# A change to a kernel

A Trainium2 kernel in Tile. Each change is traced through the code before it is run; then its result is given, and at the end why.

## The inputs

From the reference program:

~~~python
D_MODEL = 1024
BATCH = 1
SEQ = 512
DEPTH = 1
HEAD_DIM = 64
MIX_WIDTH = D_MODEL
ATTN_WIDTH = MIX_WIDTH // 2
FOURIER_WIDTH = MIX_WIDTH - ATTN_WIDTH
N_FOURIER_GROUPS = FOURIER_WIDTH // HEAD_DIM
N_Q_HEADS = ATTN_WIDTH // HEAD_DIM
Q_PER_KV = 4
N_KV_HEADS = N_Q_HEADS // Q_PER_KV
KV_WIDTH = N_KV_HEADS * HEAD_DIM
IN_PROJ_WIDTH = FOURIER_WIDTH + ATTN_WIDTH + 2 * KV_WIDTH
WINDOW = 128
BLOCK = 128
N_BUCKETS = 32
MAX_DISTANCE = 128
N_EXPERTS = 16
CAPACITY_FACTOR = 2
D_EXPERT = 1024
N_ADA = 6
EPS = 1e-6
DEPTH_2 = 2
BLOCK_Q = 128
NORM_EPS = 1e-6
MLA_HEADS = 8
MLA_Q_RANK = 256
MLA_KV_RANK = 128
MLA_NOPE = 64
MLA_ROPE = 32
MLA_V = 64
ROPE_BASE = 10000.0
DIFF_HEADS = 4
DIFF_QK = 64
DIFF_V = 2 * DIFF_QK
DIL_CONFIGS = ((128, 1), (512, 4), (2048, 16))
DIL_GROUPS = len(DIL_CONFIGS)
DIL_HEADS_PER_GROUP = 4
SB_HEADS = 4
D_FF = 2816
CONV_WIDTH = 3
EVEN_IN = sum(EVEN_SPLITS)
EVEN_OUT = MLA_HEADS * MLA_V + DIFF_HEADS * DIFF_V
SB_QKV = SB_HEADS * HEAD_DIM
def setup_inputs(seed=0):
    out = dict(first_inputs(seed))
    for name, value in second_inputs(seed + 1).items():
        if name != "x":
            out[name + "_2"] = value
    return out
def setup_inputs(seed=0):
    import zlib
    import numpy as np
    out = dict(_drawn_inputs(seed))
    spreads = {}
    factors = {'norm_mix_g': 8.0,
     'norm_ffn_g': 5.161,
     'b_fourier': 2.827,
     'q_norm_g': 8.0,
     'k_norm_g': 8.0,
     'sink': 8.0,
     'ev_cq_g_2': 6.716,
     'ev_ckv_g_2': 3.635,
     'ev_lam_k2_2': 34.176,
     'ffn_conv_b_2': 16.749,
     'ev_lam_q1_2': 8.0,
     'ev_lam_k1_2': 8.0,
     'ev_lam_q2_2': 5.296,
     'ev_subln_g_2': 8.0,
     'ev_post_g_2': 6.221,
     'od_pre_g_2': 5.303,
     'od_post_g_2': 6.708,
     'ffn_pre_g_2': 3.275,
     'ffn_post_g_2': 4.685}
    for name, (base, spread) in spreads.items():
        noise = np.random.default_rng([zlib.crc32(name.encode()), seed]).standard_normal(out[name].shape)
        drawn = base * np.exp(spread * noise) if base else spread * noise
        out[name] = __import__('jax').numpy.asarray(drawn.astype(out[name].dtype))
    for name, factor in factors.items():
        out[name] = (out[name] * factor).astype(out[name].dtype)
    return out
~~~

## The kernel

This version passes the check below. Parts that the changes do not touch are left out, as marked.

~~~python
import math
from contextlib import ExitStack
import numpy as np
import concourse.bass as bass
import concourse.tile as tile
from concourse import mybir
F32 = mybir.dt.float32
F32R = mybir.dt.float32r
BF16 = mybir.dt.bfloat16
I32 = mybir.dt.int32
U32 = mybir.dt.uint32
AF = mybir.ActivationFunctionType
OP = mybir.AluOpType
AX = mybir.AxisListType
PSUM = bass.MemoryType.PSUM
DRAM = bass.MemoryType.DRAM
S = 512
D = 1024
EPS = 1e-6
NEG = -1e30
NE = 16
CAP = 64
DFF = 2816
# ... lines 24 to 35 stand in the diff
    k = w.shape[0] // 128
    return w[:, cols].reshape(k, 128, -1, 128).transpose(1, 2, 0, 3).reshape(128, -1)
def _m(w, k0, kn, n0, nn):
    return w[k0 * 128:(k0 + kn) * 128, n0:n0 + nn].reshape(kn, 128, nn).transpose(1, 0, 2).reshape(128, -1)
def _moe_order():
    o = [("g", 0), ("u", 0)]
    for e in range(NE):
        if e + 1 < NE:
            o.append(("g", e + 1))
        o.append(("d", e))
        if e + 1 < NE:
# ... lines 47 to 49 left out
def weight_chunks(phase):
# ... lines 51 to 53 left out
    if phase == "A":
# ... lines 55 to 73 left out
        for j in range(2):
            add("u", 2048, lambda z, j=j: _s(z["w_in"][0], slice(j * 256, j * 256 + 256)))
# ... lines 76 to 78 left out
        orow = np.array(list(range(512)) + [512 + (kv * 4 + r) * 64 + d for r in range(4) for kv in range(2)
                                            for d in range(64)])
        for half in range(2):
            for h in range(2):
                add("o", 2048, lambda z, h=h, half=half: _m(z["w_out"][0][orow], 4 * h, 4, half * 512, 512))
                if half:
# ... lines 85 to 90 left out
    if phase == "C":
# ... lines 92 to 94 left out
        for j in range(4):
            cols = np.array(list(range(416 + j * 128, 544 + j * 128)) + list(range(928 + j * 128, 1056 + j * 128)))
# ... lines 97 to 99 left out
        uq = np.array([h * 96 + c for h in range(8) for c in (list(range(96)) + list(range(80, 96)) + list(range(64, 80)))])
# ... lines 101 to 104 left out
        for half in range(2):
            for h in range(2):
                add("o", 2048, lambda z, h=h, half=half: _m(z["ev_w_out_2"][0], 4 * h, 4, half * 512, 512))
    if phase in "DF":
        l = "DF".index(phase)
        for a, b in SEGS:
            for j in range(a, b):
                cols = np.array(list(range(j * 128, j * 128 + 128)) + list(range(DFF + j * 128, DFF + j * 128 + 128)))
                add("up", 2048, lambda z, cols=cols, l=l: _s(z["ffn_w_up_2"][l], cols))
            for half in range(2):
                for k0 in range(a, b, 4):
                    kn = min(4, b - k0)
                    add("down", kn * 512,
                        lambda z, k0=k0, kn=kn, half=half, l=l: _m(z["ffn_w_down_2"][l], k0, kn, half * 512, 512))
    if phase == "E":
        w = "od_w_in_2"
        def qk(q0, k0):
            cols = np.array(list(range(q0, q0 + 128)) + list(range(k0, k0 + 128)))
            add("qk", 2048, lambda z, cols=cols: _s(z[w][0], cols))
        seen = set()
        for st in ODD:
# ... lines 126 to 130 left out
            elif st not in seen:
                seen.add(st)
                if st[0] == "s":
                    qk(2304 + i * 128, 2560 + i * 128)
                else:
                    for g in range(3):
                        qk(g * 256 + i * 128, 768 + g * 256 + i * 128)
        for half in range(2):
            add("o", 2048, lambda z, half=half: _m(z["od_w_out_2"][0], 0, 4, half * 512, 512))
# ... lines 140 to 171 left out
def constants():
# ... lines 173 to 189 left out
    half, mexact = 16, 8
    n = np.abs(rel)
    nf = np.maximum(n, 1).astype(f)
    large = mexact + (np.log(nf / f(mexact)) / f(math.log(128 / mexact)) * f(half - mexact)).astype(np.int32)
    large = np.minimum(large, half - 1)
    bucket = np.where(rel > 0, half, 0) + np.where(n < mexact, n, large)
# ... lines 196 to 221 left out
    pm = np.zeros((128, 4, 4, 128))
    for i in range(4):
        for q in range(128):
            pm[q, i, q % 4, 32 * i + q // 4] = 1.0
    c["perm"] = pm.reshape(128, -1)
    c["permt"] = pm.transpose(3, 1, 2, 0).reshape(128, -1)
    c["iota"] = np.broadcast_to(np.arange(512, dtype=f), (128, 512))
    return {n: np.ascontiguousarray(v, dtype=f) for n, v in c.items()}
class Kernel:
    def __init__(self, tc, ap, out, ctx, phases="ABCDEF", taps=None):
# ... lines 232 to 234 left out
        self.chunks = [(ph, n, w) for ph in phases for n, w, _ in weight_chunks(ph)]
# ... lines 236 to 243 left out
        self.sp = pool("sp", 4)
        self.nrm = pool("nrm", 2)
        self.ps = pool("ps", 1, space=PSUM)
# ... lines 247 to 271 left out
        return self.ps.tile([128, 512], F32, name="mm", tag="mm", bufs=4)
    def tp(self):
        return self.ps.tile([128, 512], F32, name="tp", tag="tp", bufs=2)
    def av(self):
        return self.ps.tile([128, 512], F32, name="av", tag="av", bufs=2)
# ... lines 277 to 330 left out
        mm(ps, a[0], b[0], start=start, stop=False)
        mm(ps, a[0], b[1], start=False, stop=False)
        mm(ps, a[1], b[0], start=False, stop=stop)
    def split(self, hi, lo, src):
        self.nc.scalar.copy(hi, src)
        self.nc.vector.tensor_tensor(lo, src, hi.bitcast(F32), op=OP.subtract)
    def rstd(self, ssq, n, dim, add=None):
        nc, sp = self.nc, self.sp
        v, y, t = (sp.tile([128, n], F32, name="rs_" + a, tag=f"rs_{a}{n}", bufs=4 if n < 8 else 1) for a in "vyt")
        add = self.eps if add is None else add
        nc.scalar.activation(y, ssq, AF.Ln, scale=1.0 / dim, bias=add)
        nc.vector.tensor_scalar(v, ssq, 1.0 / dim, add, op0=OP.mult, op1=OP.add)
        nc.scalar.activation(y, y, AF.Exp, scale=-0.5)
# ... lines 344 to 365 left out
    def transpose_split(self, rows, c, hT, bank=None, diag=None):
# ... lines 367 to 389 left out
        nc, sp = self.nc, self.sp
# ... lines 391 to 394 left out
        self.nc.scalar.activation(v, ssq, AF.Identity, scale=1.0 / D, bias=self.eps)
# ... lines 396 to 398 left out
    def proj_s(self, hT, w, ps, kn=8):
# ... lines 400 to 406 left out
    def proj_m(self, lhs, name, chunks, tot, cols, evac, residue=False, banks=None, tail=0, fill=None, hook=None, scale=None, lag=1):
# ... lines 408 to 442 left out
    def pool(self, es, name, bufs=1, **k):
        return es.enter_context(self.tc.tile_pool(name=name, bufs=bufs, reuse_waits="tile", **k))
    def phase_a(self, moe, pre):
        nc, tc, sp = self.nc, self.tc, self.sp
        with ExitStack() as es:
# ... lines 448 to 458 left out
            rows = {"g1": g1, "g2": moe.tile([128, D], F32, name="row_g2")}
# ... lines 460 to 559 left out
            pm = self.av()
# ... lines 561 to 568 left out
            pm = self.av()
# ... lines 570 to 576 left out
            def second(i):
                if i == 0:
                    accs = [sums(3), sums(1)]
                    pm = self.mm()
# ... lines 581 to 594 left out
            qz = p.tile([128, 4, 2, 512], F32, name="qz")
            nc.gpsimd.memset(qz[64:, :, 0, :], 0.0)
            nc.gpsimd.memset(qz[:64, :, 1, :], 0.0)
            kT = p.tile([128, 512], F32, name="kT")
# ... lines 599 to 667 left out
                es_ = sp.tile([128, 8], F32, name="es", bufs=2)
# ... lines 669 to 712 left out
            def ahead(n):
                for _ in range(n):
                    self.fetch(next(late), self.pre, NPRE)
            ahead(2)
            o0 = self.pos
            def after(ci):
                self.fetch(o0 + 2 + ci + ci * FILL[9], self.wp, 2)
                if ci == 1:
                    ahead(NPRE - 2)
            px = self.pool(es, "a_x")
# ... lines 723 to 725 left out
            for half in range(2):
                sl = slice(half * 512, half * 512 + 512)
                def evac(c, ps):
                    nc.vector.tensor_tensor(self.x[:, c, sl], self.x[:, c, sl], ps, op=OP.add)
                    if half:
# ... lines 731 to 733 left out
                self.proj_m(yT, "o", 2, 8, 512, evac, tail=4 * half, scale=g1[:, sl], fill=(lambda i: fill(FILL[9 + i], self.tp)) if half else after)
    def t5_bias(self, p, tmp):
# ... lines 736 to 740 left out
        ps = self.tp()
        self.pin(nc.tensor.matmul(ps[:8], tab, t5[:33], start=True, stop=True))
        v = tmp.tile([8, 512], F32, name="t5v")
        nc.scalar.copy(v, ps[:8])
# ... lines 745 to 752 left out
    def fourier_mats(self, p, tmp):
# ... lines 754 to 757 left out
        for n in ("cd", "sd"):
# ... lines 759 to 764 left out
            nc.scalar.copy(m[:64, :, :64], p4[:64, :, 0])
# ... lines 766 to 768 left out
    def fourier(self, att, uE, uO, yT, mats):
# ... lines 770 to 776 left out
        for dst, u, m in ((va, uE, mats[0]), (vb, uO, mats[1])):
            for s in range(2):
# ... lines 779 to 782 left out
                nc.scalar.copy(dst[:, s], ps)
        ps = self.tp()
# ... lines 785 to 787 left out
        for d in range(4):
            sl = slice(d * 128, (d + 1) * 128)
# ... lines 790 to 801 left out
            self.split(yT[0][:, d], yT[1][:, d], y)
    def router(self, ep, ones):
        nc, sp = self.nc, self.sp
# ... lines 805 to 807 left out
        wr = pr.tile([128, 2, 8, NE], F32, name="wr")
        nc.gpsimd.dma_start(wr[:, 0], self.ap["w_router"].rearrange("(k p) e -> p k e", p=128))
        nc.vector.scalar_tensor_tensor(wr[:, 1], wr[:, 0], -1.0, self.a2[:, :, None].to_broadcast([128, 8, NE]),
                                       op0=OP.mult, op1=OP.mult)
        ps = self.tp()
        for k in range(8):
            nc.tensor.matmul(ps[:1, :NE], self.sh2[:, k:k + 1], wr[:, 0, k], start=(k == 0), stop=(k == 7))
        crow = pr.tile([1, NE], F32, name="crow")
        nc.scalar.activation(crow, ps[:1, :NE], AF.Copy, scale=-1.0)
        ps = self.tp()
        nc.tensor.matmul(ps[:, :NE], ones[:1], crow, start=True, stop=True)
        con = pr.tile([128, NE], F32, name="con")
        nc.scalar.copy(con, ps[:, :NE])
        ps = self.tp()
        nc.tensor.transpose(ps[:16, :128], self.mod2.rearrange("p t k -> p (t k)"), self.ident)
        flat = pr.tile([16, 128], F32, name="flat")
        nc.scalar.copy(flat, ps[:16, :128])
        md = self.dram.tile([16, 128], F32, name="md")
        nc.gpsimd.dma_start(md, flat)
        mod = pr.tile([128, 2, D], F32, name="mod")
        self.hd = self.dram.tile([S, D], F32, name="hd")
        self.affT = pr.tile([32 + NE, 256], F32, name="affT")
        nc.gpsimd.memset(self.affT, 0.0)
        aff = pr.tile([128, 4, 32 + NE], F32, name="aff")
        nc.gpsimd.memset(aff, 0.0)
        def route(c):
            if c == 0:
                self.pin(nc.gpsimd.dma_start(mod.rearrange("p t d -> p (t d)"),
                                             bass.AP(tensor=md.tensor, offset=md.offset, ap=[[0, 128], [1, 2 * D]])))
            r = self.rstd(self.ssq(self.x[:, c]), 1, D)
            xn = self.nrm.tile([128, D], F32, name="xn", tag="xn")
            nc.scalar.activation(xn, self.x[:, c], AF.Copy, scale=r)
# ... lines 840 to 846 left out
        def logits(c, r):
            hT = pr.tile([128, 8, 128], F32, name="h2T", bufs=2)
            for g in range(2):
# ... lines 850 to 856 left out
                else:
                    nc.scalar.copy(dst, pt)
            yield
            pl = self.tp()[:, :NE]
            for k in range(8):
                nc.tensor.matmul(pl, hT[:, k], wr[:, 1, k], start=(k == 0), stop=(k == 7))
            e = sp.tile([128, NE], F32, name="re")
# ... lines 864 to 867 left out
            nc.scalar.activation(e, e, AF.Exp, scale=-1.0, bias=m, accum_out=den)
            nc.vector.reciprocal(den, den)
            p0 = c // 2 * 32
            nc.vector.tensor_scalar(aff[:, c, p0:p0 + NE], e, den, None, op0=OP.mult)
            yield
            pt = self.tp()
            nc.tensor.transpose(pt[:p0 + NE, :128], aff[:, c, :p0 + NE], self.ident)
            nc.vector.tensor_copy(self.affT[p0:p0 + NE, c % 2 * 128:c % 2 * 128 + 128], pt[p0:p0 + NE, :128])
        return route
    def phase_b(self, er, ep, after):
        nc, tc, sp = self.nc, self.tc, self.sp
# ... lines 879 to 881 left out
        for i in range(2 + NRAW):
            if i == 2 + NFIRST:
                self.pin(nc.sync.dma_start(self.hd[384:], self.last))
            ins = self.fetch(self.pos + i, *((self.wp, 2) if i < 2 else (pc, NRAW)))
            if i >= 2 + NFIRST:
                self.pin(ins)
        idxT = sp.tile([128, NE], F32, name="idxT", bufs=1)
        gT = sp.tile([128, NE], F32, name="gT", bufs=1)
        idxg = sp.tile([CAP, NE], I32, name="idxg", bufs=1)
        affT, pr = self.affT, self.pr
        M = 32 + NE
        vm = pr.tile([M, CAP], F32, name="vm")
        iu = pr.tile([M, CAP], U32, name="iu")
        vi = pr.tile([M, 2, 2, CAP], F32, name="vi")
        nc.gpsimd.memset(vi, 0.0)
        for r in range(CAP // 8):
            s8 = slice(8 * r, 8 * r + 8)
            nc.vector.max(out=vm[:, s8], in_=affT)
            nc.vector.max_index(out=iu[:, s8], in_max=vm[:, s8], in_values=affT)
            if r < CAP // 8 - 1:
                nc.vector.match_replace(out=affT, in_to_replace=vm[:, s8], in_values=affT, imm_value=-1.0)
        dup2 = lambda t: t[:, None].to_broadcast([NE, 2, CAP])
        nc.vector.tensor_copy(vi[:NE, 1], dup2(iu[:NE]))
        nc.vector.tensor_scalar(vi[32:, 1], dup2(iu[32:, ::-1]), 256.0, None, op0=OP.add)
        nc.scalar.copy(vi[:NE, 0], dup2(vm[:NE]))
        nc.scalar.copy(vi[32:, 0], dup2(vm[32:, ::-1]))
        pt = self.tp()
        for t in (1, 0):
            nc.tensor.transpose(pt[:, t * 64:t * 64 + M], vi[:, t].rearrange("p a b -> p (a b)"), self.ident[:M, :M])
        tv = sp.tile([128, 2, 2, NE], F32, name="tv", bufs=1)
        nc.vector.tensor_copy(tv, pt[:, :128].rearrange("p (t h e) -> p t h e", t=2, h=2)[:, :, :, :NE])
        ge = sp.tile([128, NE], F32, name="ge", bufs=1)
        nc.vector.tensor_tensor(ge, tv[:, 0, 0], tv[:, 0, 1], op=OP.is_ge)
        nc.vector.tensor_tensor(idxT, tv[:, 1, 0], tv[:, 1, 1], op=OP.subtract)
        nc.vector.tensor_tensor(idxT, idxT, ge, op=OP.mult)
# ... lines 917 to 927 stand in the diff
        ring = [(self.wp, 2)] * 2 + [(pc, NRAW)] * NRAW
        self.rings = (ring * 12 * NE)[:12 * NE - len(ring) - NPRE]
        self.late = 3
        xs = {}
        xfull = pw.tile([128, 2, len(WHOLE), 128], F32, name="xfull", bufs=1)
        afull = pw.tile([128, len(WHOLE), 128], F32, name="afull", bufs=1)
        nc.gpsimd.memset(xfull, 0.0)
        nc.gpsimd.memset(afull, 0.0)
        def gather(e):
            xg = self.nrm.tile([128, D], F32, name="xn", tag="xn")
            nc.gpsimd.indirect_dma_start(out=xg[:CAP], out_offset=None, in_=self.hd[:, :],
                                         in_offset=bass.IndirectOffsetOnAxis(ap=idxg[:, e:e + 1], axis=0))
            yield
            st = pw.tile([128, 8, 128], F32R, name="xs")
            xs[e] = st, xfull[:, e % 2]
            for g in range(2):
                pt = self.tp()
                for k in range(4):
                    kk = 4 * g + k
                    nc.tensor.transpose(pt[:, k * CAP:(k + 1) * CAP], xg[:CAP, kk * 128:(kk + 1) * 128],
                                        self.ident[:CAP, :CAP])
                t = pt[:, :4 * CAP].rearrange("p (k c) -> p k c", k=4)
                self.split(st[:, 4 * g:4 * g + 4, :CAP], st[:, 4 * g:4 * g + 4, CAP:], t)
                for n, k in enumerate(WHOLE):
                    if k // 4 == g:
                        nc.scalar.copy(xfull[:, e % 2, n, :CAP], t[:, k % 4])
                yield
        def prod(name, stat, full, hooks):
            ps = [self.mm() for _ in range(2)]
            k = 0
            for j in range(4):
                for w in self.pieces(name, 1024, [i - 2 * j for i in WHOLE]):
                    for gen in hooks.get(k, ()):
                        next(gen, None)
                    for half in range(2):
                        sl = slice(half * 512, half * 512 + 512)
                        if k in WHOLE:
                            nc.tensor.matmul(ps[half], full[:, WHOLE.index(k)], w[:, sl], start=(k == 0), stop=(k == 7))
                            continue
                        for q in range(2):
                            nc.tensor.matmul(ps[half], stat[:, k], w[q][:, 0, sl],
# ... lines 969 to 972 left out
        def first(t, e, hooks):
            ps = prod(t, *xs[e], hooks)
            if t == "g":
                d = pw.tile([128, D], F32, name="ag", bufs=1)
            else:
                d = self.nrm.tile([128, D], F32, name="xn", tag="xn")
            asb[t, e] = d
            for half in range(2):
                nc.scalar.copy(d[:, half * 512:half * 512 + 512], ps[half])
        act = {}
        def activ(e):
            a = [asb.pop((t, e)) for t in "gu"]
            last = e + 1 == NE
            st = pw.tile([128, 8, 128], F32R, name="act", tag="xs" if last else "act", bufs=2 if last else 1)
            full = xfull[:, NE % 2] if last else afull
            act[e] = st, full
            for g in range(2):
# ... lines 990 to 994 left out
                                         start=True, stop=True)
                sg = pw.tile([128, 4, CAP], F32, name="sg", bufs=1)
                nc.scalar.activation(sg, pg.rearrange("p (k c) -> p k c", k=4)[:, :, :CAP], AF.Silu)
                nc.vector.tensor_tensor(sg, sg, pu.rearrange("p (k c) -> p k c", k=4)[:, :, :CAP], op=OP.mult)
                self.split(st[:, 4 * g:4 * g + 4, :CAP], st[:, 4 * g:4 * g + 4, CAP:], sg)
                for n, k in enumerate(WHOLE):
                    if k // 4 == g:
# ... lines 1002 to 1008 stand in the diff
            if pm is None:
                ep.close()
                pm = self.pool(er, "b_m", side="right")
# ... lines 1012 to 1085 stand in the diff
        for n in range(len(units) + 2):
            for m in (n, n - 1, n - 2):
                if 0 <= m < len(units):
                    next(units[m], None)
    def causal(self, pool, lhs, rhs, bias, scale):
        nc, sp = self.nc, self.sp
        s = pool.tile([128, 1280], F32, name="sc", tag="sc", bufs=4)
        mx = sp.tile([128, 4], F32, name="c_mx")
        den = sp.tile([128, 4], F32, name="c_den")
        for i in range(4):
# ... lines 1096 to 1100 left out
            nc.vector.tensor_scalar(mx[:, i:i + 1], mx[:, i:i + 1], -scale, None, op0=OP.mult)
            nc.scalar.activation(s[:, o:o + W], s[:, o:o + W], AF.Exp, bias=mx[:, i:i + 1], scale=scale,
                                 accum_out=den[:, i:i + 1])
        return s, den
    def causal_t(self, pool, s):
        nc = self.nc
        outs = []
        for j in range(4):
# ... lines 1109 to 1116 left out
            else:
                nc.scalar.copy(pT[:, :W], pt[:, :W])
            outs.append(pT[:, :W])
        return outs
    def gain(self, pool, name, off=0, tag="gain"):
        return self.row_load(pool, name, D, off, tag=tag, pin=True)
    def open_c(self, es):
        self.c_h = self.pool(es, "c_h")
        self.c_hT = self.pair_tile(self.c_h, "hT")
        return self.normer(self.gain(self.moe, "ev_pre", 0, "row_sh2"), self.c_hT, self.tp)
    def phase_c(self, after):
        nc, tc, sp = self.nc, self.tc, self.sp
        lam_init = 0.8 - 0.6 * math.exp(-0.3 * 0)
        hp, hT = self.c_h, self.c_hT
        with ExitStack() as es:
            ep = es.enter_context(ExitStack())
            p = self.pool(ep, "c_p")
            qz = p.tile([128, 4, 2, S], F32, name="qz")
            kT2 = p.tile([128, 4, S], F32, name="kT2")
            dv = p.tile([128, 4, S], F32, name="dv")
            kTs = p.tile([128, 2, S], F32, name="kTs")
            V = p.tile([128, 4, S], F32, name="V")
# ... lines 1139 to 1159 left out
            nc.gpsimd.memset(qz[64:, :, 0, :], 0.0)
            nc.gpsimd.memset(qz[:64, :, 1, :], 0.0)
# ... lines 1162 to 1164 left out
            def evac(c, ps):
# ... lines 1166 to 1169 left out
                nc.scalar.copy(kr[:, c], ps[:, 384:416])
# ... lines 1171 to 1176 left out
                sl = slice(c * 128, (c + 1) * 128)
                self.split(cT[0][:, :, sl], cT[1][:, :, sl], pt[:, :384].rearrange("p (k t) -> p k t", k=3))
            self.proj_m(hT, "a", 2, 8, 416, evac)
            for h in range(4):
                for t, w in enumerate(self.pieces("dqk", 128)):
                    ps = self.mm()
                    self.proj_s(hT, w, ps)
                    if t == 0:
                        nc.scalar.copy(qz[:64, h, 0], ps[:64])
                        nc.vector.tensor_copy(qz[64:, h, 1], ps[64:])
                    else:
                        nc.scalar.copy(kT2[:, h], ps)
            self.proj_m(hT, "dv", 2, 8, 512, lambda c, ps: nc.scalar.copy(dv[:, c], ps))
# ... lines 1190 to 1202 left out
            for t in range(2):
                nc.scalar.copy(kTs[64:, t], pt[64:])
# ... lines 1205 to 1207 left out
            wq = list(self.pieces("uq", 1024))
            wk = next(self.pieces("ukv", 1024))
            for c in range(4):
                sl = slice(c * 128, (c + 1) * 128)
                ps = self.mm()
                self.mm3(ps, (cT[0][:, 2, sl], cT[1][:, 2, sl]), (wk[0][:, 0, 512:], wk[1][:, 0, 512:]), True, True)
                nc.scalar.copy(V[:, c], ps)
            scale = float((64 + 32) ** -0.5)
            osum = {}
            def latent(h):
                hh, t = divmod(h, 2)
                if t == 0:
# ... lines 1220 to 1222 left out
                    nc.scalar.copy(kTs[:64, 0], psk[:64])
# ... lines 1224 to 1227 left out
                qT = p.tile([128, S], F32, name="qT", bufs=2)
                nc.scalar.copy(qT[:64], ps[:64])
                nc.vector.tensor_tensor(qT[64:], ps[64:], rq[64:], op=OP.mult)
                yield
                s, r = self.causal(p, qT, kTs[:, t], cm, scale)
                nc.vector.reciprocal(r, r)
                yield
# ... lines 1235 to 1240 left out
                if t == 0:
                    osum[hh] = self.nrm.tile([128, D], F32, name="xn", tag="xn")[:, :512].rearrange(
# ... lines 1243 to 1246 left out
                if t == 1:
# ... lines 1248 to 1250 left out
                    self.split(yT[0][:, hh], yT[1][:, hh], pt)
            def differential(h):
                db = p.tile([128, S], F32, name="db", bufs=2)
                nc.gpsimd.dma_start(db, self.ap["alibi"][:, h * S:(h + 1) * S])
                yield
                s1, d1 = self.causal(p, qz[:, h, 0], kT2[:, h], db, 0.125)
                s2, d2 = self.causal(p, qz[:, h, 1], kT2[:, h], db, 0.125)
# ... lines 1258 to 1266 left out
                yield
# ... lines 1268 to 1273 left out
                o4f = self.nrm.tile([128, D], F32, name="xn", tag="xn")[:, :512]
# ... lines 1275 to 1286 left out
                nc.scalar.activation(yT[0][:, 4 + h], pt, AF.Copy, scale=gsub)
# ... lines 1288 to 1291 left out
            p = self.pool(es, "c_o")
            self.out_proj(p, yT, "o", 2, 8, "ev_post", 0, after(p))
    def out_proj(self, p, yT, name, chunks, tot, gain, off, nxt):
        nc = self.nc
        post = self.row_load(p, gain, D, off)
        nc.gpsimd.tensor_scalar(post, post, -0.5, None, op0=OP.mult)
        os_ = p.tile([128, 4, D], F32, name="osb")
        first = {}
        for half in range(2):
            sl = slice(half * 512, half * 512 + 512)
            def evac(c, ps):
                s = self.ssq(ps)
                nc.vector.tensor_tensor(os_[:, c, sl], ps, post[:, sl], op=OP.mult)
                if half == 0:
                    first[c] = self.half_sum(s)
                else:
                    return lambda: (self.post_norm(c, os_[:, c], first[c], s), nxt(c))
            self.proj_m(yT, name, chunks, tot, 512, evac, tail=2 * half)
    def phase_e(self, hT, after):
        nc, tc, sp = self.nc, self.tc, self.sp
        with ExitStack() as es:
            p = self.pool(es, "e_p")
            V = p.tile([128, 4, 4, 256], F32, name="Vo")
            yT = self.pair_tile(p, "yT", 4)
            hp = es.enter_context(ExitStack())
# ... lines 1317 to 1323 left out
            permt = permt.rearrange("p (i c q) -> p i c q", i=4, c=4)
            def value(t):
                dst = V[:, 1:3] if t else V[:, 0::3]
                def evac(c, ps):
                    ps = ps.rearrange("p (t n) -> p t n", t=2)
                    if c % 2:
                        nc.vector.tensor_copy(dst[:, :, c], ps)
# ... lines 1331 to 1337 stand in the diff
                kT = p.tile([128, S], F32, name="kT", bufs=3)
                for t, w in enumerate(self.pieces("qk", 128)):
# ... lines 1340 to 1349 stand in the diff
                exps = []
                yield
                for t in range(2):
                    a = p.tile([128, 1280], F32, name="sba", bufs=2)
                    for i in range(4):
                        W, o = 128 * (i + 1), 64 * i * (i + 1)
                        z = self.mm()[:, :W]
                        nc.tensor.matmul(z, qz[:, t, i * 128:(i + 1) * 128], kT[:, :W], start=True, stop=True)
                        t1 = p.tile([128, S], F32, name="t1", bufs=2)[:, :W]
                        t2 = a[:, o:o + W]
                        nc.scalar.activation(t1, z, AF.Abs)
                        nc.scalar.activation(t1, t1, AF.Exp, scale=-1.0)
# ... lines 1362 to 1369 left out
                    yield
                for t, a in enumerate(exps):
                    pTs = self.causal_t(p, a)
                    po = self.av()
                    vs = slice(pr * 128, pr * 128 + 128)
                    for j in range(4):
                        nc.tensor.matmul(po[:, 128 * j:], V[:, 3, j, vs], pTs[j], start=(j == 0), stop=(j == 3))
                    sl = slice(t * 64, t * 64 + 64)
                    self.split(yT[0][sl, 2 + pr], yT[1][sl, 2 + pr], po[sl])
                    yield
# ... lines 1380 to 1400 left out
            def dilated(pr):
# ... lines 1402 to 1408 left out
                def near(qz, kT):
                    for t in range(2):
                        for i in range(4):
                            j0 = max(0, i - 1)
                            W = (i - j0 + 1) * 128
                            ps = self.mm()
                            nc.tensor.matmul(ps[:, :W], qz[:, t, i * 128:(i + 1) * 128], kT[:, j0 * 128:j0 * 128 + W],
                                             start=True, stop=True)
                            nc.vector.tensor_tensor_reduce(s0[t][:, i, 256 - W:], ps[:, :W], d0[:, t, 256 - W:], 1.0, NEG,
                                                           op0=OP.add, op1=OP.max, accum_out=mx[:, 0, i, t:t + 1])
                def far(g, db, qz, kT):
                    for t in range(2):
# ... lines 1421 to 1437 stand in the diff
                yield
                m0 = permute(mx[:, 0], perm, False)
                mp = sp.tile([128, 4, 2], F32, name="d_mp", bufs=2)
                nc.vector.tensor_tensor(mp, mx[:, 1], mx[:, 2], op=OP.max)
                nc.vector.tensor_tensor(mp, mp, m0, op=OP.max)
                mn = permute(mp, permt, True)
                for m in (mp, mn):
                    nc.vector.tensor_scalar(m, m, -0.125, None, op0=OP.mult)
                yield
                den = sp.tile([128, 3, 4, 2], F32, name="d_den", bufs=2)
                for t in range(2):
                    for i in range(4):
                        a = 128 if i == 0 else 0
                        nc.scalar.activation(s0[t][:, i, a:], s0[t][:, i, a:], AF.Exp, bias=mn[:, i, t:t + 1], scale=0.125,
                                             accum_out=den[:, 0, i, t:t + 1])
                    for g in (1, 2):
                        for c in range(4):
                            s = s12[g - 1][t][:, c]
                            nc.scalar.activation(s, s, AF.Exp, bias=mp[:, c, t:t + 1], scale=0.125,
# ... lines 1457 to 1463 left out
                yield
# ... lines 1465 to 1471 left out
                yield
                for t in range(2):
                    po = self.av()
                    vs = slice(pr * 128, pr * 128 + 128)
                    po4 = po.rearrange("p (a c) -> p c a", c=4)
                    for g in range(2):
# ... lines 1478 to 1481 left out
                        nc.scalar.copy(pT, pt)
# ... lines 1483 to 1500 left out
                    sl = slice(t * 64, t * 64 + 64)
                    self.split(yT[0][sl, pr], yT[1][sl, pr], po[sl])
                    yield
# ... lines 1504 to 1510 left out
            p = self.pool(es, "e_o")
            self.out_proj(p, yT, "o", 1, 4, "od_post", 0, after(p))
    def phase_ffn(self, l, hT, after):
        nc, tc, sp = self.nc, self.tc, self.sp
        with ExitStack() as es:
            p = self.pool(es, "f_p")
            post = self.row_load(p, "ffn_post", D, l * D)
            nc.gpsimd.tensor_scalar(post, post, -0.5, None, op0=OP.mult)
            os_ = p.tile([128, 4, D], F32, name="osb")
            aT = self.pair_tile(p, "aT", 11)
            def gated(j, pss):
                u = []
                for t, ps in enumerate(pss):
                    ch = t * NF + j
                    y = p.tile([128, S], F32, name=f"cv{t}", bufs=2)
                    nc.scalar.activation(y, ps, AF.Identity, scale=self.vcol(f"convw{l}", 88 + ch),
                                         bias=self.vcol(f"convb{l}", ch))
                    nc.vector.scalar_tensor_tensor(y[:, 1:], ps[:, :S - 1], self.vcol(f"convw{l}", 44 + ch), y[:, 1:],
                                                   op0=OP.mult, op1=OP.add)
                    nc.vector.scalar_tensor_tensor(y[:, 2:], ps[:, :S - 2], self.vcol(f"convw{l}", ch), y[:, 2:],
# ... lines 1531 to 1534 left out
                self.split(aT[0][:, j % 11], aT[1][:, j % 11], u[0])
            first = {}
            for si, (a, b) in enumerate(SEGS):
                for j in range(a, b):
                    ws = self.pieces("up", 128)
                    if j == 0:
                        pss = [self.mm(), self.mm()]
                        self.proj_first(hT, list(ws), pss)
# ... lines 1543 to 1551 left out
                for half in range(2):
                    sl = slice(half * 512, half * 512 + 512)
                    def evac(c, ps):
                        o = os_[:, c, sl]
                        if si == 0:
                            nc.scalar.copy(o, ps)
# ... lines 1558 to 1561 left out
                        if half == 0:
                            first[c] = self.half_sum(s)
                        else:
                            return lambda: (self.post_norm(c, os_[:, c], first[c], s), nxt(c))
                    self.proj_m(aT, "down", 3, 11, 512, evac, banks=[self.av] * 2 + [self.tp] * 2, tail=2 * half * si)
    def store_chunk(self, c):
        self.nc.sync.dma_start(self.out[c * 128:(c + 1) * 128], self.x[:, c])
def build(tc, ap, out, phases="ABCDEF", taps=None):
    with ExitStack() as ctx:
# ... lines 1571 to 1587 left out
        k.phase_e(hT[0], pre("ffn_pre", D))
        k.phase_ffn(1, hT[0], lambda pool: k.store_chunk)
def pack(z, phases="ABCDEF"):
# ... lines 1591 to 1593 left out
    a["rows"] = row_bank(z)
# ... lines 1595 to 1597 left out
    a["wts"] = np.concatenate([np.ascontiguousarray(fn(z)).reshape(-1) for ph in phases
                               for _, _, fn in weight_chunks(ph)])
    return {n: np.ascontiguousarray(v) for n, v in a.items()}
def kernel(**inputs):
    import concourse.bacc as bacc
    from concourse.bass_utils import run_bass_kernel_spmd
# ... lines 1604 to 1608 left out
    out = nc.dram_tensor("out", (S, D), F32, kind="ExternalOutput").ap()
# ... lines 1610 to 1612 left out
    return np.asarray(r.results[0]["out"]).reshape(1, S, D)
~~~

## The check

Each version is built for the chip and then run in the instruction-level simulator with its race detector on. The run must end, and the outputs must be finite and agree with the reference within bounds. A version can fail by a data race, a semaphore race, a deadlock, NaN or inf, wrong values, a read of memory that it has not written, or a refusal by the build. The simulator fills memory that was never written with NaN and refuses most reads of bytes that still belong to an earlier tile. Tile gives a tile its slot at its first write; tiles of one tag take their slots in the order in which the code first writes them, while other ready work may be reordered; a deadlock over slots is found when the kernel is built.

## Change 1, to the kernel above

~~~diff
--- before.py
+++ after.py
@@ -24,12 +24,11 @@
 NF = DFF // 128
 SEGS = ((0, 11), (11, 22))
 CW = 2048
-NPRE, NRAW, NPART = 6, 5, 3
+NPRE, NRAW, NPART = 6, 7, 2
 WHOLE = (5,)
 ROUTE = ((), (0,), (0, 1), (0, 1, 2, 3, 1, 2, 3, 2, 3))
 SIDE = ()
 NFIRST = 4
-GROUPS = {1: (0, 1), 3: (2, 3), 5: (4, 5), 6: (6,), 7: (7,)}
 FILL = (0, 2, 2, 3, 3, 2, 2, 2, 0, 0, 0)
 ODD = ("v0 v1 d0 d0 d0 d0 d0 d0 d0 d0 s0 d1 s0 d1 s0 d1 d0 d1 d1 s0 d1 s1 s0 d1 d1 s1 d1 s1 s1 s1").split()
 def _s(w, cols):
@@ -917,11 +916,6 @@
         nc.vector.tensor_tensor(idxT, idxT, tv[:, 1, 1], op=OP.add)
         nc.vector.tensor_copy(idxg, idxT[:CAP])
         nc.vector.tensor_tensor(gT, tv[:, 0, 0], tv[:, 0, 1], op=OP.max)
-        idxp, gp = (sp.tile([128, NE // 2], F32, name=n, bufs=1) for n in ("idxp", "gp"))
-        for i in range(2):
-            h = slice(i * CAP, i * CAP + CAP)
-            nc.vector.tensor_copy(idxp[h], idxT[h, i::2])
-            nc.vector.tensor_copy(gp[h], gT[h, i::2])
         self.er.close()
         pw = self.pool(el, "b_w", 2)
         pm = None
@@ -1002,7 +996,6 @@
                         nc.scalar.copy(full[:, n, :CAP], sg[:, k % 4])
                 yield
         ys = {}
-        rows = {}
         def down(e, hooks):
             nonlocal pm, iota
             ps = prod("d", *act.pop(e), hooks)
@@ -1012,74 +1005,53 @@
                 self.parts = ([(self.wp, 3)] * 3 + [(pm, NPART)] * NPART) * 8 * NE
                 del self.parts[(3 * NE - 4) * (8 - len(WHOLE)):]
                 iota = self.const_load(pm, "iota")
-            own, other = (slice(i * CAP, i * CAP + CAP) for i in (e % 2, 1 - e % 2))
-            if e % 2 == 0:
-                rows[e // 2] = pm.tile([128, D], F32, name="yt", bufs=1)
-            t = rows[e // 2]
+            y = pm.tile([128, 2, D], F32R, name="y", bufs=2)
             for half in range(2):
                 sl = slice(half * 512, half * 512 + 512)
-                a = pm.tile([128, 512], F32, name="ya", bufs=2)
-                nc.scalar.copy(a[own], ps[half][other])
-                nc.vector.tensor_tensor(t[own, sl], ps[half][own], a[own], op=OP.add)
+                t = pm.tile([128, 512], F32, name="mt", bufs=2)
+                nc.vector.scalar_tensor_tensor(t, ps[half], gT[:, e:e + 1], self.g2[:, sl], op0=OP.mult, op1=OP.mult)
+                self.split(y[:, 0, sl], y[:, 1, sl], t)
+            ph = pm.tile([128, S], F32R, name="ph", bufs=2)
+            nc.vector.tensor_scalar(ph, iota, idxT[:, e:e + 1], None, op0=OP.is_equal)
+            ys[e] = (y, ph)
         iota = None
-        def pair(p, n):
-            t = rows.pop(p)
-            y = pm.tile([128, 2, D], F32R, name="y", bufs=3)
-            ph = pm.tile([128, S], F32R, name="ph", bufs=3)
-            ys[p] = y, ph
-            for i in range(n):
-                sl = slice(i * D // n, (i + 1) * D // n)
-                nc.vector.scalar_tensor_tensor(t[:, sl], t[:, sl], gp[:, p:p + 1], self.g2[:, sl], op0=OP.mult, op1=OP.mult)
-                if i == 0:
-                    nc.vector.tensor_scalar(ph, iota, idxp[:, p:p + 1], None, op0=OP.is_equal)
-                    yield
-                self.split(y[:, 0, sl], y[:, 1, sl], t[:, sl])
-            yield
-        def scatter(ps_, c):
+        def scatter(es, c):
             for half in range(2):
                 sl = slice(half * 512, half * 512 + 512)
                 ps = self.av()
                 n = 0
-                for p in ps_:
-                    y, ph = ys[p]
+                for e in es:
+                    y, ph = ys[e]
                     for q in range(2):
                         n += 1
                         nc.tensor.matmul(ps, ph[:, c * 128:(c + 1) * 128], y[:, q, sl], start=(n == 1),
-                                         stop=(n == 2 * len(ps_)))
+                                         stop=(n == 2 * len(es)))
                 xc = self.x[:, c, sl]
                 nc.vector.tensor_tensor(xc, xc, ps, op=OP.add)
                 yield
-        def scatters(ps_):
+        def scatters(es):
             for c in range(4):
-                yield from scatter(ps_, c)
+                yield from scatter(es, c)
         gath, acts, none = gather(0), None, iter(())
         for _ in range(3):
             next(gath)
-        scat = fin = none
+        scat = none
         for t, e in _moe_order():
             if t == "g":
                 gath = gather(e + 1) if e + 1 < NE else none
-                first(t, e, {0: [gath], 1: [acts or none], 3: [acts or none], 4: [scat], 7: [scat]})
+                first(t, e, {0: [gath], 1: [acts or none], 3: [acts or none], 4: [scat], 5: [scat], 6: [scat], 7: [scat]})
             elif t == "u":
-                fresh = fin is not none
-                first(t, e, {1: [fin], 2: [gath], 3: [none if fresh else scat], 4: [gath], 5: [fin],
-                             7: [none if fresh else scat]})
-                fin = none
+                first(t, e, {1: [scat], 2: [gath], 3: [scat], 4: [gath], 5: [scat], 7: [scat]})
                 acts = activ(e)
             else:
-                down(e, {1: [acts], 3: [acts], 4: [scat], 5: [scat], 6: [scat], 7: [scat]} if e + 2 == NE else {})
-                if e % 2:
-                    p = e // 2
-                    fin = pair(p, 2 if e + 1 == NE else 1)
-                    if p in GROUPS:
-                        list(scat)
-                        scat = scatters(GROUPS[p]) if e + 1 < NE else none
-        list(fin)
+                down(e, {1: [acts], 3: [acts]} if e + 2 == NE else {})
+                list(scat)
+                scat = scatters([e - 1, e]) if e % 2 and e + 1 < NE else none
         el.close()
         self.table()
         nxt = after()
         for c in range(4):
-            list(scatter(GROUPS[NE // 2 - 1], c))
+            list(scatter([NE - 2, NE - 1], c))
             nxt(c)
     def pipeline(self, units):
         units = list(units)
@@ -1331,7 +1303,9 @@
                     else:
                         nc.scalar.copy(dst[:, :, c], ps)
                 self.proj_m(hT, "v", 2, 8, 512, evac, residue=t == 1)
-            def qk(scale=1.0):
+            def qk(scale=1.0, residue=False):
+                order = lambda t: t.rearrange("p (a c) -> p c a", c=4) if residue else t
+                place = lambda t: t.rearrange("p (c a) -> p c a", c=4) if residue else t
                 qz = p.tile([128, 2, S], F32, name="qz", bufs=3)
                 nc.gpsimd.memset(qz[64:, 0], 0.0)
                 nc.gpsimd.memset(qz[:64, 1], 0.0)
@@ -1340,10 +1314,10 @@
                     ps = self.mm()
                     self.proj_s(hT, w, ps)
                     if t == 0:
-                        nc.scalar.activation(qz[:64, 0], ps[:64], AF.Copy, scale=scale)
-                        nc.vector.tensor_scalar(qz[64:, 1], ps[64:], scale, None, op0=OP.mult)
+                        nc.scalar.activation(place(qz[:64, 0]), order(ps[:64]), AF.Copy, scale=scale)
+                        nc.vector.tensor_scalar(place(qz[64:, 1]), order(ps[64:]), scale, None, op0=OP.mult)
                     else:
-                        nc.scalar.copy(kT, ps)
+                        nc.scalar.copy(place(kT), order(ps))
                 return qz, kT
             def stick(pr):
                 qz, kT = qk(0.125)
@@ -1421,17 +1395,17 @@
                         ps = self.mm()
                         for c in range(4):
                             sl = slice(c * 128, (c + 1) * 128)
-                            nc.tensor.matmul(ps[:, sl], qz[:, t, c::4], kT[:, c::4], start=True, stop=True)
+                            nc.tensor.matmul(ps[:, sl], qz[:, t, sl], kT[:, sl], start=True, stop=True)
                         for c in range(4):
                             sl = slice(c * 128, (c + 1) * 128)
                             nc.vector.tensor_tensor_reduce(s12[g - 1][t][:, c], ps[:, sl], db[:, t], 1.0, NEG,
                                                            op0=OP.add, op1=OP.max, accum_out=mx[:, g, c, t:t + 1])
                 o0 = qk()
                 yield
-                o1 = qk()
+                o1 = qk(residue=True)
                 near(*o0)
                 yield
-                o2 = qk()
+                o2 = qk(residue=True)
                 far(1, d1, *o1)
                 yield
                 far(2, d2, *o2)
~~~

### Trace

1. The diff, hunk by hunk.
- Constants: `NRAW` 5→7 (pool `pc`), `NPART` 3→2 (pool `pm`); `GROUPS` removed.
- Routing end: `idxp`, `gp` (two [128, 8] tiles in `sp`) removed.
- `down`: `rows`, `yt`, `ya` removed; `y` and `ph` are now per expert, bufs 3→2; new tag `mt` with bufs 2; scalars come from `gT[:, e:e + 1]` and `idxT[:, e:e + 1]`.
- `pair` removed; `scatter` indexes `ys` by expert; hooks of `g`, `u`, `d` change; the tail scatters `[NE - 2, NE - 1]`.
- `qk(residue=True)` stores q and k permuted; `far` slices contiguously.

2. Names. `pair(`, `fin`, `fresh`, `rows`, `idxp`, `gp` and `GROUPS` have no remaining use in the printed part of `phase_b`. The `rows` dictionary in `phase_a` is another local. `idxT` and `gT` are in `sp` with bufs=1 and are written before `gather(0)`, so the new reads have writers. This closes.

3. Are rows 64..127 of `idxT` and `gT` valid for expert e? `dup2` writes `vi[:, t]` as [rows, 2, CAP] with the same values in both copies. The transpose gives 128 partitions, (copy, slot), so partition 64+s equals partition s. `tv` copies all 128 partitions, and `idxT`, `gT` are full [128, 16]. Columns of `vi` rows 16..31 are zeroed by the memset. Both halves of column e are written and equal.

4. Does the sum stay right? `stat` carries hi in columns 0..63 and lo in 64..127, so `ps[half]` has hi products in rows 0..63 and lo products in 64..127. The whole chunk k=5 uses `full`, whose columns 64..127 were memset to zero, so it adds only to rows 0..63. The old code added the two row halves before scaling. The new one scales all 128 rows by the gate and `self.g2[:, sl]`, then the one-hot `ph` has a 1 in the same token column for partitions s and 64+s; the contraction over 128 partitions adds them. The arithmetic is linear and the finite result agrees up to rounding.

5. Operands. `scalar_tensor_tensor(t, ps[half], gT[:, e:e + 1], self.g2[:, sl])` has one PSUM tensor input and one SBUF tensor, all starting at partition 0. The Trainium skill's PSUM page allows VectorE at most one tensor input from PSUM, and a pointer scalar does not count. `ps[half]` is complete through `stop` at k=7 by Tile's dependency. `split` writes F32R halves of `y`; `ph` is written by `is_equal` as before. Legal.

6. Slots of `y` and `ph` with bufs=2. d(0) takes slot 0, d(1) slot 1, then `scat = scatters([0, 1])`, eight yields (4 chunks × 2 halves). Could d(2) ask for slot 0 while reads by `scat` are still to be emitted? The printed order is g(e+1), d(e), and then, in partly omitted lines, what must be u(e+1). After d(1): u(2) advances `scat` at k = 1, 3, 5, 7, four times; g(3) at 4, 5, 6, 7, four times. That is eight, and every matmul lies before its yield, so all reads of `y` 0 and 1 stand in the code before d(2) writes. In `prod` the hook call comes before the `if k in WHOLE` test, so k=5 fires; that `continue` belongs to the `half` loop. Middle trip: d(7), u(8), g(9), d(8): the same count.

7. Last trip. d(13) makes `scatters([12, 13])`; u(14) and g(15) finish it whether u(15) precedes or follows d(14). After d(14), `scat` is `none`; after d(15), `e + 1 < NE` is false. The tail reads `ys[14]`, `ys[15]`, in slots 0 and 1, with no later writer, in `pm`, whose stack `er` is not closed by `el.close()`. d(14) keeps hooks for `acts`. Each pair is scattered exactly once, eight pairs. `list(scat)` on an exhausted generator does nothing.

8. PSUM in `scatter`: four matmuls into one `av` bank, start at n=1, stop at n=4 = 2·len(es). `av` has two slots; each is read by the add before the yield. No second group opens in that bank. Closed.

9. `mt`: two halves, two slots, each read by `split`, two instructions ahead of the next expert's write; Tile orders reuse.

10. Weight rings. Prefetch `range(2 + NRAW)` is 9: two `wp`, seven `pc`. `ring` has nine entries in the same order. `rings` is cut to 192 − 9 − 6 = 177 entries. The pinned fetches are i = 6, 7, 8, after the `hd[384:]` store at i = 6. `parts` is 5·128 = 640 long, cut at 44·7 = 308, so it suffices. Do two `pm` part slots suffice? `prod` uses each piece's matmuls before drawing the next, so five slots cycle in order. The body of `pieces` is left out.

11. Space. `pc` grows by two raw chunks of 2048 F32, 16 KiB. In `pm`: `yt` −4, `ya` −4, `y` −8, `ph` −2, `mt` +4, one part slot about −8: −22 KiB. The steady state shrinks by about 6 KiB. Before d(0), however, `pm` is not open and `pc` coexists with the router's pools or with `pw` and `ep`; those sizes are partly left out, so that total cannot be formed. This remains an open risk of a refusal.

12. Residue layout. `order(ps)` at (c, a) reads column 4a+c; `place` writes column 128c+a. So `qz[:, t, 128c:128c+128]` holds tokens c, c+4, …, exactly the old `c::4`; the first column for c=1 is token 1, the last for c=3 is token 511. `kT` is permuted alike. Halves `qz[64:, 0]` and `qz[:64, 1]` remain zero by memset. `near(*o0)` takes an unpermuted pair; `o1`, `o2` go only to `far`; `stick` calls `qk(0.125)` without residue. Biases `d1`, `d2` keep the same index order, since the scores are in the same places.

13. Operands of step 12: fp32 PSUM reads with step 4 start element-aligned, partition from dim 0; outputs are SBUF. ScalarE and VectorE may read PSUM so. Shapes [64, 4, 128] match on both sides. Slots `qz`, `kT` bufs=3 are unchanged.

14. Weighing. No certain fault was met. The riskiest new access is the reuse of the two `y` slots, closed by the eight hook calls of `{1: [scat], … 7: [scat]}` in u plus `{4…7}` in g before the next `down`. What remains is the 16 KiB of `pc` before `pm` opens. A pass is forecast, with a build refusal for space as the main alternative.

Verdict before the run: it passes the check (chance of passing: 83 in 100).

### Result

The version passed the check. It also gave the right result on a Trainium2 chip.

## Why change 1 passed

A near version produced NaN or inf:

~~~text
NonfiniteError: hd_1580 has 18432 nan elements, 28.125% of the runs that the gather moves
~~~

From that version to this one (the hunks that bear on the fault; 7 others are left out):

~~~diff
--- before.py
+++ after.py
@@ -25,10 +25,9 @@
 SEGS = ((0, 11), (11, 22))
 CW = 2048
-NPRE, NRAW, NPART = 6, 4, 4
+NPRE, NRAW, NPART = 6, 7, 2
 WHOLE = (5,)
 ROUTE = ((), (0,), (0, 1), (0, 1, 2, 3, 1, 2, 3, 2, 3))
 SIDE = ()
 NFIRST = 4
-GROUPS = {1: (0, 1), 3: (2, 3), 5: (4, 5), 6: (6,), 7: (7,)}
 FILL = (0, 2, 2, 3, 3, 2, 2, 2, 0, 0, 0)
 ODD = ("v0 v1 d0 d0 d0 d0 d0 d0 d0 d0 s0 d1 s0 d1 s0 d1 d0 d1 d1 s0 d1 s1 s0 d1 d1 s1 d1 s1 s1 s1").split()
~~~

The easiest break is the single number `NRAW`. The store of token rows 384 to 511 sits inside the prefetch loop: `for i in range(2 + NRAW):` with `if i == 2 + NFIRST:` guarding `self.hd[384:], self.last`. With `NFIRST = 4` the guard is true at i = 6 only. Here `NRAW` is 7, so i runs 0 to 8 and the store is issued. The kernel before had 5, so i = 6 was its last trip.

The near version had `NRAW` 4. There i ends at 5, the guard is never true and those 128 rows are not stored by this line. Its message fits: one gather moves 64 rows of 1024, or 65536 elements; 18432 NaN elements are 28.125% of that, exactly 18 rows. Likely these are the tokens of one expert that lie at 384 or above, read from `hd` while still holding the simulator's fill. The message does not name the store.

The deciding rule is in the code: the loop must reach `2 + NFIRST`, so `NRAW` must be at least 5. The simulator's NaN fill exposes the miss.

The other rewrites hold as well: all eight steps of a pair's scatter are issued, through four `scat` hooks in u and four in g, before the next `down` reuses a `y` slot; and `place` with `order` puts tokens c, c+4, … into contiguous columns.

The trace in hindsight. Step 10 held the deciding fact: the range is 9 trips and the `hd[384:]` store stands at i = 6. It did not ask whether a smaller `NRAW` would skip that store, and step 14 named the `y` slots as the riskiest access instead. Recounted, 177, 308 and the eight hook calls agree with the code.

The result settles step 11's open doubt, since the build found space with two more raw chunks, and step 10's about the two `pm` part slots. The size of a part slot and the body of `pieces` rested on left-out lines, as did the order of u in step 6.

To carry over. When a buffer count such as `NRAW` also bounds a loop, check every `if i == ...` inside that loop at the new bound, since a needed store may hang on a trip that no longer happens.
